# A change to a kernel

A Trainium2 kernel in Tile for eight cores. Each change is traced through the code before it is run; then its result is given, and at the end why.

## The inputs

From the reference program:

~~~python
D_MODEL = 1024
BATCH = 1
SEQ = 2048
DEPTH = 1
D_MIX = D_MODEL
D_POOL = D_MIX // 2
D_DN = D_MIX - D_POOL
POOL_WINDOWS = (2, 4, 8, 16)
N_POOL_GROUPS = len(POOL_WINDOWS)
POOL_GROUP = D_POOL // N_POOL_GROUPS
DN_HEAD_DIM = 128
DN_HEADS = D_DN // DN_HEAD_DIM
CONV_WIDTH = 4
CHUNK = 64
NORM_EPS = 1e-6
SPLIT_SIZES = (D_POOL, D_POOL, D_DN, D_DN, D_DN, D_DN, DN_HEADS, DN_HEADS)
D_IN = sum(SPLIT_SIZES)
kernel_name = "hymba_pool_gated_deltanet_block"
_drawn_inputs = setup_float32
def setup_float32(seed: int = 0) -> dict:
    key = jax.random.key(0)
    ks = jax.random.split(key, 12)
    f32 = jnp.float32
    x = jax.random.normal(ks[0], (BATCH, SEQ, D_MODEL), f32)
    norm_w = 1.0 + 0.02 * jax.random.normal(ks[1], (DEPTH, D_MODEL), f32)
    w_in = jax.random.normal(ks[2], (DEPTH, D_MODEL, D_IN), f32) * D_MODEL ** -0.5
    pool_w = jax.random.normal(ks[3], (DEPTH, N_POOL_GROUPS, POOL_GROUP, POOL_GROUP), f32) * POOL_GROUP ** -0.5
    pool_scale = 1.0 + 0.1 * jax.random.normal(ks[4], (DEPTH, D_POOL), f32)
    conv_w = jax.random.normal(ks[5], (DEPTH, CONV_WIDTH, 3 * D_DN), f32) * CONV_WIDTH ** -0.5
    a_log = jnp.log(jax.random.uniform(ks[6], (DEPTH, DN_HEADS), f32, 1.0, 16.0))
    dt = jnp.exp(jax.random.uniform(ks[7], (DEPTH, DN_HEADS), f32, np.log(1e-3), np.log(1e-1)))
    dt_bias = dt + jnp.log(-jnp.expm1(-dt))
    dn_norm_w = 1.0 + 0.02 * jax.random.normal(ks[8], (DEPTH, DN_HEAD_DIM), f32)
    w_out = jax.random.normal(ks[9], (DEPTH, D_MIX, D_MODEL), f32) * D_MIX ** -0.5
    final_norm_w = 1.0 + 0.02 * jax.random.normal(ks[10], (D_MODEL,), f32)
    return {"x": x, "norm_w": norm_w, "w_in": w_in, "pool_w": pool_w, "pool_scale": pool_scale,
            "conv_w": conv_w, "a_log": a_log, "dt_bias": dt_bias, "dn_norm_w": dn_norm_w,
            "w_out": w_out, "final_norm_w": final_norm_w}
def setup_float32(seed=0):
    import zlib
    import numpy as np
    out = dict(_drawn_inputs(seed))
    spreads = {}
    factors = {'norm_w': 3.425, 'dn_norm_w': 7.617, 'final_norm_w': 2.917}
    for name, (base, spread) in spreads.items():
        noise = np.random.default_rng([zlib.crc32(name.encode()), seed]).standard_normal(out[name].shape)
        drawn = base * np.exp(spread * noise) if base else spread * noise
        out[name] = __import__('jax').numpy.asarray(drawn.astype(out[name].dtype))
    for name, factor in factors.items():
        out[name] = (out[name] * factor).astype(out[name].dtype)
    return out
def setup_inputs():
    return {k: jnp.asarray(v).astype(jnp.bfloat16) for k, v in setup_float32(0).items()}
~~~

## The kernel

This version passes the check below.

~~~python
import numpy as np
import ml_dtypes
import concourse.bass as bass
from concourse import mybir
BF = mybir.dt.bfloat16
F32 = mybir.dt.float32
AF = mybir.ActivationFunctionType
OP = mybir.AluOpType
NT = 256
HALO = 16
W = NT + HALO
EPS = 1e-6
NH = 4
WINDOWS = (2, 4, 8, 16)
LEVELS = (2, 4, 8, 16, 32, 64)
def input_shard_spec():
    return {}
def _consts():
    i = np.arange(128)
    ident = np.eye(128)
    triu = (i[:, None] <= i[None, :]).astype(np.float32)
    slow = (i[:, None] > i[None, :]).astype(np.float32)
    ones = np.ones((128, 128))
    c = i[None, :]
    m1 = -((c % 2 == 1) & (i[:, None] == c - 1)).astype(np.float32)
    cols = [ident, triu, slow, ones, m1, m1.T]
    for b in LEVELS:
        c = np.array([x for x in range(128) if (x // b) % 2 == 1])
        cols.append(-(((i[:, None] // b) + 1) == (c[None, :] // b)).astype(np.float32))
    return np.concatenate(cols, axis=1).astype(ml_dtypes.bfloat16)
def _percore():
    t = np.ones((8, 128, 65), np.float32)
    for g, w in enumerate(WINDOWS):
        for s in range(16):
            t[0, :, g * 16 + s] = w / min(s + 1, w)
    t[0, :, 64] = 0.0
    return t
def kernel(tc, ins, outs):
    nc = tc.nc
    x, w_in, w_out = ins["x"], ins["w_in"], ins["w_out"]
    out = outs[0]
    cst = _consts()
    cst_d = nc.inline_tensor(cst, name="cst_tab")
    per_d = nc.inline_tensor(_percore(), name="per_tab")
    CW = cst.shape[1]
    from contextlib import ExitStack
    with ExitStack() as es:
        sb = es.enter_context(tc.sbuf_pool(name="sb", bufs=1))
        pp = es.enter_context(tc.psum_pool(name="pp", bufs=1))
        def S(shape, dt, name, tag=None):
            return sb.tile(shape, dt, name=name, tag=tag or name)
        def PA(shape=(128, 512), name="pa"):
            return pp.tile(list(shape), F32, name=name, tag="pa", bufs=2)
        def PB(shape=(128, 512), name="pb"):
            return pp.tile(list(shape), F32, name=name, tag="pb", bufs=3)
        def TL(name="tl"):
            return pp.tile([128, 512], F32, name=name, tag="tl", bufs=3)
        mm = nc.tensor.matmul
        act = nc.scalar.activation
        tt = nc.vector.tensor_tensor
        stt = nc.vector.scalar_tensor_tensor
        ts = nc.vector.tensor_scalar
        nc.scalar.preload_act_table_set("natural_log_exp_and_others")
        zt = S([128, 512], BF, "zt", "junk")
        nc.vector.memset(zt[:], 0.0)
        pw_ = PB(name="psw")
        for _ in range(12):
            mm(pw_[:, :], lhsT=zt[:, 0:128], rhs=zt[:, :], start=True, stop=True)
        cs = S([128, CW], BF, "cs")
        nc.scalar.dma_start(out=cs[:], in_=cst_d[:, :])
        def wload(c0, n, name, eng=None, parts=1):
            t = S([128, 8, n], BF, name)
            m = n // parts
            for i in range(parts):
                (eng or nc.sync).dma_start(out=t[:, :, i * m:(i + 1) * m],
                                           in_=w_in[0, :, c0 + i * m:c0 + (i + 1) * m].rearrange("(k p) c -> p k c", p=128))
            return t
        w_ba = wload(3072, 8, "w_ba", nc.scalar)
        adt = S([128, 2, NH], BF, "adt")
        nc.scalar.dma_start(out=adt[:, 0, :], in_=ins["a_log"][0, :].partition_broadcast(128))
        nc.scalar.dma_start(out=adt[:, 1, :], in_=ins["dt_bias"][0, :].partition_broadcast(128))
        pid = nc.sync.partition_id()
        xb = [S([128, 1024], BF, f"xb{t}") for t in range(2)]
        xh = S([HALO, 1024], BF, "xh")
        nc.sync.dma_start(out=xh[:], in_=x[0, bass.ds(((pid + 7) & 7) * NT + NT - HALO, HALO), :])
        for t in range(2):
            nc.sync.dma_start(out=xb[t][:], in_=x[0, bass.ds(pid * NT + t * 128, 128), :])
        pc = S([128, 65], F32, "pc")
        nc.sync.dma_start(out=pc[:], in_=per_d[bass.ds(pid, 1), :, :].rearrange("o p c -> (o p) c"))
        ident = cs[:, 0:128]
        triu = cs[:, 128:256]
        slow = cs[:, 256:384]
        ones = cs[:, 384:512]
        m1 = cs[:, 512:640]
        m1t = cs[:, 640:768]
        mlev = [cs[:, 768 + 64 * j: 832 + 64 * j] for j in range(6)]
        vr = S([56, 128], BF, "vr")
        vr2 = S([5, 128], BF, "vr2")
        nc.gpsimd.dma_start(out=vr[48:56, :], in_=ins["norm_w"][0, :].rearrange("(k p) -> k p", p=128))
        nc.gpsimd.dma_start(out=vr[0:48, :], in_=ins["conv_w"][0, :, :].rearrange("k (b p) -> (k b) p", p=128))
        nc.gpsimd.dma_start(out=vr2[0:4, :], in_=ins["pool_scale"][0, :].rearrange("(k p) -> k p", p=128))
        nc.gpsimd.dma_start(out=vr2[4:5, :], in_=ins["dn_norm_w"][0:1, :])
        w_k = wload(1536, 512, "w_k", None, 2)
        w_v = wload(2048, 512, "w_v")
        w_pu = wload(0, 512, "w_pu")
        w_q = wload(1024, 512, "w_q")
        w_dz = wload(2560, 512, "w_dz")
        w_pz = wload(512, 512, "w_pz")
        pw = S([128, 4, 128], BF, "pw")
        nc.sync.dma_start(out=pw[:], in_=ins["pool_w"][0, :, :, :].rearrange("g c d -> c g d"))
        w_o = S([128, 8, 1024], BF, "w_o")
        nc.sync.dma_start(out=w_o[:], in_=w_out[0, :, :].rearrange("(k p) c -> p k c", p=128))
        fnw = S([128, 1024], BF, "fnw")
        nc.sync.dma_start(out=fnw[:], in_=ins["final_norm_w"][:].partition_broadcast(128))
        epst = S([128, 4], F32, "epst")
        nc.vector.memset(epst[:, 0:1], EPS)
        nc.vector.memset(epst[:, 1:2], 1.0)
        nc.vector.memset(epst[:, 2:3], 128.0 * EPS * EPS)
        nc.vector.memset(epst[:, 3:4], 0.0)
        half = S([128, 8], F32, "half")
        nc.vector.memset(half[:], 0.5)
        psv = PB(name="psv")
        mm(psv[:, 0:56], lhsT=vr[:, :], rhs=cs[0:56, 0:56], start=True, stop=True)
        vec = S([128, 61], F32, "vec")
        nc.vector.tensor_copy(out=vec[:, 0:56], in_=psv[:, 0:56])
        convw = vec[:, 0:48]
        normw = vec[:, 48:56]
        pscale = vec[:, 56:60]
        dnw = vec[:, 60:61]
        ssq = S([128, 3], F32, "ssq")
        junk = S([128, 1024], BF, "junk")
        junk2 = S([128, 1024], BF, "junk2", "ob1")
        ssb = S([128, 3], F32, "ssb")
        lnv = S([128, 3], F32, "lnv")
        rstd = S([128, 3], F32, "rstd")
        dg = S([128, 3, 128], BF, "dg")
        for t, n, src in ((2, HALO, xh), (0, 128, xb[0]), (1, 128, xb[1])):
            act(junk[0:n, 0:512], src[0:n, 0:512], AF.Square, accum_out=ssq[0:n, t:t + 1])
            nc.vector.tensor_tensor_reduce(out=junk2[0:n, 0:512], in0=src[0:n, 512:1024], in1=src[0:n, 512:1024],
                                           scale=1.0 / 1024.0, scalar=EPS, op0=OP.mult, op1=OP.add,
                                           accum_out=ssb[0:n, t:t + 1])
            act(lnv[0:n, t:t + 1], ssq[0:n, t:t + 1], AF.Ln, bias=ssb[0:n, t:t + 1], scale=1.0 / 1024.0)
            act(rstd[0:n, t:t + 1], lnv[0:n, t:t + 1], AF.Exp, scale=-0.5)
            if t == 2:
                tt(out=rstd[0:n, 2:3], in0=rstd[0:n, 2:3], in1=pc[0:n, 64:65], op=OP.mult)
            ts(out=dg[0:n, t, 0:n], in0=cs[0:n, 0:n], scalar1=rstd[0:n, t:t + 1], scalar2=None, op0=OP.mult)
        xnT = S([128, 8, W], BF, "xnT")
        for t in range(2):
            for hf in range(2):
                ps = PA(name="psx")
                for k in range(4):
                    kk = hf * 4 + k
                    mm(ps[:, k * 128:(k + 1) * 128], lhsT=xb[t][:, kk * 128:(kk + 1) * 128],
                       rhs=dg[:, t, :], start=True, stop=True)
                if hf == 0 or t == 0:
                    tt(out=xnT[:, hf * 4:hf * 4 + 4, HALO + t * 128:HALO + (t + 1) * 128],
                       in0=ps[:, :].rearrange("p (k s) -> p k s", k=4),
                       in1=normw[:, hf * 4:hf * 4 + 4].unsqueeze(2).to_broadcast([128, 4, 128]), op=OP.mult)
                else:
                    for k in range(4):
                        act(xnT[:, 4 + k, HALO + t * 128:HALO + (t + 1) * 128], ps[:, k * 128:(k + 1) * 128],
                            AF.Copy, scale=normw[:, 4 + k:5 + k])
        ps = PA(name="psh")
        for k in range(8):
            mm(ps[:, k * HALO:(k + 1) * HALO], lhsT=xh[:, k * 128:(k + 1) * 128], rhs=dg[0:HALO, 2, 0:HALO],
               start=True, stop=True)
        tt(out=xnT[:, :, 0:HALO], in0=ps[:, 0:8 * HALO].rearrange("p (k s) -> p k s", k=8),
           in1=normw[:, 0:8].unsqueeze(2).to_broadcast([128, 8, HALO]), op=OP.mult)
        psb = PB(name="psba")
        for t in range(2):
            for k in range(8):
                mm(psb[:, t * 8:(t + 1) * 8], lhsT=xnT[:, k, HALO + t * 128:HALO + (t + 1) * 128],
                   rhs=w_ba[:, k, :], start=(k == 0), stop=(k == 7))
        ba = S([128, 2, 8], F32, "ba")
        nc.vector.tensor_copy(out=ba[:], in_=psb[:, 0:16].rearrange("p (t c) -> p t c", t=2))
        beta = S([128, 8], F32, "beta")
        b3 = beta[:, :].rearrange("p (t h) -> p t h", t=2)
        act(b3, ba[:, :, 0:4], AF.Exp, scale=-1.0)
        nc.vector.tensor_scalar_add(out=beta[:], in0=beta[:], scalar1=1.0)
        nc.vector.reciprocal(out=beta[:], in_=beta[:])
        z = S([128, 8], F32, "zdt")
        z3 = z[:, :].rearrange("p (t h) -> p t h", t=2)
        tt(out=z3, in0=ba[:, :, 4:8], in1=adt[:, 1:2, :].to_broadcast([128, 2, 4]), op=OP.add)
        za = S([128, 8], F32, "za")
        stt(out=za[:], in0=z[:], scalar=-1.0, in1=z[:], op0=OP.mult, op1=OP.max)
        act(za[:], za[:], AF.Exp, scale=-1.0)
        act(za[:], za[:], AF.Ln, bias=epst[:, 1:2])
        sp = S([128, 8], F32, "sp")
        stt(out=sp[:], in0=z[:], scalar=0.0, in1=za[:], op0=OP.max, op1=OP.add)
        ea = S([128, 4], F32, "ea")
        act(ea[:], adt[:, 0, :], AF.Exp)
        g = S([128, 8], BF, "g")
        stt(out=g[:, :].rearrange("p (t h) -> p t h", t=2), in0=sp[:, :].rearrange("p (t h) -> p t h", t=2),
            scalar=-1.0, in1=ea[:, :].unsqueeze(1).to_broadcast([128, 2, 4]), op0=OP.mult, op1=OP.mult)
        psg = PB(name="psg")
        mm(psg[:, 0:8], lhsT=triu, rhs=g[:], start=True, stop=True)
        mm(psg[:, 8:16], lhsT=ones, rhs=g[:], start=True, stop=True)
        mm(psg[:, 16:24], lhsT=slow, rhs=g[:], start=True, stop=True)
        edec = S([128, 24], F32, "edec")
        act(edec[:], psg[:, 0:24], AF.Exp)
        eg, dec, ekd = edec[:, 0:8], edec[:, 8:16], edec[:, 16:24]
        gm = S([128, 8, 128], BF, "gm")
        tt(out=gm[:], in0=slow.unsqueeze(1).to_broadcast([128, 8, 128]),
           in1=g[:, :].unsqueeze(2).to_broadcast([128, 8, 128]), op=OP.mult)
        dm = S([128, 8, 128], BF, "dm")
        egr = S([128, 8, 128], BF, "egr")
        for t in range(2):
            ps = PB(name="psd")
            for h in range(NH):
                mm(ps[:, h * 128:(h + 1) * 128], lhsT=gm[:, t * 4 + h, :], rhs=triu, start=True, stop=True)
            act(dm[:, t * 4:(t + 1) * 4, :], ps[:, :].rearrange("p (h c) -> p h c", h=4), AF.Exp)
            tt(out=dm[:, t * 4:(t + 1) * 4, :], in0=dm[:, t * 4:(t + 1) * 4, :],
               in1=triu.unsqueeze(1).to_broadcast([128, 4, 128]), op=OP.mult)
            ps = PB(name="pse")
            for h in range(NH):
                mm(ps[:, h * 128:(h + 1) * 128], lhsT=g[:, t * 4 + h:t * 4 + h + 1].to_broadcast([128, 128]),
                   rhs=triu, start=True, stop=True)
            last_exp = act(egr[:, t * 4:(t + 1) * 4, :], ps[:, :].rearrange("p (h c) -> p h c", h=4), AF.Exp)
        psv2 = PB(name="psv2")
        mm(psv2[:, 0:5], lhsT=vr2[:, :], rhs=cs[0:5, 0:5], start=True, stop=True)
        nc.vector.tensor_copy(out=vec[:, 56:61], in_=psv2[:, 0:5])
        cd = S([128, 48, 128], BF, "cd")
        for b in (4, 5, 6, 7, 8, 9, 10, 11, 0, 1, 2, 3):
            cv = cd[:, :, :].rearrange("p (k b) c -> p k b c", k=4)[:, :, b, :]
            wv = convw.rearrange("p (k b) -> p k b", k=4)[:, :, b]
            nc.gpsimd.tensor_tensor(out=cv, in0=ident.unsqueeze(1).to_broadcast([128, 4, 128]),
                                    in1=wv.unsqueeze(2).to_broadcast([128, 4, 128]), op=OP.mult)
        deci = S([128, 8, 128], BF, "deci")
        nc.gpsimd.tensor_tensor(out=deci[:], in0=ident.unsqueeze(1).to_broadcast([128, 8, 128]),
                                in1=dec.unsqueeze(2).to_broadcast([128, 8, 128]), op=OP.mult)
        def project(wt, blk, off, n, ps, c0=0):
            for k in range(8):
                mm(ps[:, c0:c0 + n], lhsT=wt[:, k, blk * 128:(blk + 1) * 128], rhs=xnT[:, k, off:off + n],
                   start=(k == 0), stop=(k == 7))
        def qkv(wt, cb, name, evac):
            pre = sb.tile([128, 4, 260], BF, name=name + "_pre", tag="pre", bufs=2)
            res = S([128, 4, NT], BF, name)
            for hp in range(2):
                for h in (2 * hp, 2 * hp + 1):
                    ps = PA(name="psp")
                    project(wt, h, HALO - 4, 260, ps)
                    if evac == "v" or (evac == "m" and h % 2):
                        nc.vector.tensor_copy(out=pre[:, h, :], in_=ps[:, 0:260])
                    else:
                        nc.scalar.copy(out=pre[:, h, :], in_=ps[:, 0:260])
                ps = PB(name="psc")
                for j in range(2):
                    h = 2 * hp + j
                    for k in range(4):
                        mm(ps[:, j * 256:(j + 1) * 256], lhsT=cd[:, k * 12 + cb + h, :],
                           rhs=pre[:, h, 1 + k:1 + k + 256], start=(k == 0), stop=(k == 3))
                with tc.issue_after(last_exp.ins):
                    act(res[:, 2 * hp:2 * hp + 2, :], ps[:, :].rearrange("p (h s) -> p h s", h=2), AF.Silu)
            return res
        kT = qkv(w_k, 4, "kT", "v")
        ksq = S([128, 4, NT], BF, "ksq")
        for hp in range(2):
            tt(out=ksq[:, 2 * hp:2 * hp + 2, :], in0=kT[:, 2 * hp:2 * hp + 2, :], in1=kT[:, 2 * hp:2 * hp + 2, :], op=OP.mult)
        pss = PB(name="pss")
        for t in range(2):
            for h in range(NH):
                mm(pss[:, t * 4 + h:t * 4 + h + 1], lhsT=ksq[:, h, t * 128:(t + 1) * 128], rhs=ones[:, 0:1],
                   start=True, stop=True)
        sse = S([128, 8], F32, "sse")
        nc.vector.tensor_scalar_add(out=sse[:], in0=pss[:, 0:8], scalar1=EPS)
        kn = S([128, 8], F32, "kn")
        nc.gpsimd.tensor_tensor(out=kn[:], in0=sse[:], in1=half[:], op=OP.pow)
        am = S([128, 8], F32, "am")
        nc.vector.reciprocal(out=am[:], in_=sse[:])
        tt(out=am[:], in0=am[:], in1=beta[:], op=OP.mult)
        kds = S([128, 8], F32, "kds")
        tt(out=kds[:], in0=am[:], in1=ekd, op=OP.mult)
        da = S([128, 8, 128], BF, "da")
        for t in range(2):
            tt(out=da[:, t * 4:(t + 1) * 4, :], in0=dm[:, t * 4:(t + 1) * 4, :],
               in1=am[:, t * 4:(t + 1) * 4].unsqueeze(2).to_broadcast([128, 4, 128]), op=OP.mult)
        P_, Q_, A_, N_, RT = [], [], [], [], []
        for t in range(2):
            P_.append(S([128, 4, 128], BF, f"P{t}"))
            Q_.append(S([128, 4, 128], BF, f"Q{t}"))
            A_.append(S([128, 4, 128], BF, f"A{t}"))
            N_.append(S([128, 4, 128], BF, f"N{t}"))
            RT.append([S([128, 4, 128], BF, f"RT{t}_{b}") for b in LEVELS])
            for r in RT[t]:
                nc.vector.memset(r[:], 0.0)
        def split(ap, b, which):
            return ap.rearrange("p h (j two b) -> p h j two b", two=2, b=b)[:, :, :, which, :]
        for t in range(2):
            ps = PB(name="pskk")
            for h in range(NH):
                kk = kT[:, h, t * 128:(t + 1) * 128]
                mm(ps[:, h * 128:(h + 1) * 128], lhsT=kk, rhs=kk, start=True, stop=True)
            tt(out=N_[t][:], in0=ps[:, :].rearrange("p (h c) -> p h c", h=4), in1=da[:, t * 4:(t + 1) * 4, :],
               op=OP.mult)
            ps = PB(name="psnt")
            for h in range(NH):
                mm(ps[:, h * 128:(h + 1) * 128], lhsT=N_[t][:, h, :], rhs=ident, start=True, stop=True)
            nc.scalar.copy(out=A_[t][:], in_=ps[:, :].rearrange("p (h c) -> p h c", h=4))
            tt(out=P_[t][:], in0=N_[t][:], in1=m1.unsqueeze(1).to_broadcast([128, 4, 128]), op=OP.mult)
            tt(out=P_[t][:], in0=P_[t][:], in1=ident.unsqueeze(1).to_broadcast([128, 4, 128]), op=OP.add)
            tt(out=Q_[t][:], in0=A_[t][:], in1=m1t.unsqueeze(1).to_broadcast([128, 4, 128]), op=OP.mult)
            tt(out=Q_[t][:], in0=Q_[t][:], in1=ident.unsqueeze(1).to_broadcast([128, 4, 128]), op=OP.add)
        vT = qkv(w_v, 8, "vT", "s")
        def c64(ps, t, b):
            return ps[:, t * 256:(t + 1) * 256].rearrange("p (h j b) -> p h j b", h=4, b=b)
        for li, b in enumerate(LEVELS):
            nj = 64 // b
            ps = TL("psr")
            psp = TL("psp2")
            psq = TL("psq2") if b < 64 else None
            for t in range(2):
                for h in range(NH):
                    mm(c64(ps, t, b)[:, h, :, :], lhsT=A_[t][:, h, :],
                       rhs=split(P_[t][:], b, 1)[:, h, :, :], start=True, stop=True)
                tt(out=split(RT[t][li][:], b, 1), in0=c64(ps, t, b),
                   in1=mlev[li].rearrange("p (j b) -> p j b", b=b).unsqueeze(1).to_broadcast([128, 4, nj, b]),
                   op=OP.mult)
            for t in range(2):
                rt = RT[t][li]
                for h in range(NH):
                    mm(c64(psp, t, b)[:, h, :, :], lhsT=Q_[t][:, h, :],
                       rhs=split(rt[:], b, 1)[:, h, :, :], start=True, stop=True)
                if b < 64:
                    for h in range(NH):
                        o = c64(psq, t, b)[:, h, :, :]
                        mm(o, lhsT=ident, rhs=split(Q_[t][:], b, 0)[:, h, :, :], start=True, stop=False)
                        mm(o, lhsT=rt[:, h, :], rhs=split(Q_[t][:], b, 0)[:, h, :, :], start=False, stop=True)
                tt(out=split(P_[t][:], b, 1), in0=c64(psp, t, b), in1=split(P_[t][:], b, 1), op=OP.add)
                if psq is not None:
                    nc.scalar.copy(out=split(Q_[t][:], b, 0), in_=c64(psq, t, b))
        kv = [S([128, 4, 256], BF, f"kv{t}") for t in range(2)]
        kd = [S([128, 4, 128], BF, f"kd{t}") for t in range(2)]
        qks = [S([128, 4, 128], BF, f"qks{t}") for t in range(2)]
        qe = [S([128, 4, 128], BF, f"qe{t}") for t in range(2)]
        wu = [S([128, 4, 256], BF, f"wu{t}") for t in range(2)]
        def bc(v, t):
            return v[:, t * 4:(t + 1) * 4].unsqueeze(2).to_broadcast([128, 4, 128])
        for t in range(2):
            ps = PB(name="pskt")
            for h in range(NH):
                mm(ps[:, h * 128:(h + 1) * 128], lhsT=kT[:, h, t * 128:(t + 1) * 128], rhs=ident, start=True, stop=True)
            p3 = ps[:, :].rearrange("p (h c) -> p h c", h=4)
            tt(out=kv[t][:, :, 0:128], in0=p3, in1=bc(eg, t), op=OP.mult)
            tt(out=kd[t][:], in0=p3, in1=bc(kds, t), op=OP.mult)
            ps = PB(name="psvt")
            for h in range(NH):
                mm(ps[:, h * 128:(h + 1) * 128], lhsT=vT[:, h, t * 128:(t + 1) * 128], rhs=ident, start=True, stop=True)
            tt(out=kv[t][:, :, 128:256], in0=ps[:, :].rearrange("p (h c) -> p h c", h=4), in1=bc(kn, t), op=OP.mult)
        for t in range(2):
            for hp in range(2):
                ps = PB(name="pswu")
                for j in range(2):
                    h = 2 * hp + j
                    mm(ps[:, j * 256:(j + 1) * 256], lhsT=P_[t][:, h, :], rhs=kv[t][:, h, :], start=True, stop=True)
                o, i_ = wu[t][:, 2 * hp:2 * hp + 2, :], ps[:, :].rearrange("p (h c) -> p h c", h=2)
                if hp == 0:
                    nc.scalar.copy(out=o, in_=i_)
                else:
                    nc.vector.tensor_copy(out=o, in_=i_)
        A0 = S([128, 4, 128], BF, "A0")
        A1T = S([128, 4, 128], BF, "A1T")
        B0 = S([128, 4, 128], BF, "B0")
        GT = [S([128, 4, 128], BF, f"GT{t}") for t in range(2)]
        G1P = S([128, 4, 128], BF, "G1P")
        mb = S([128, 4, 256], BF, "mb")
        ps = PB(name="psa0")
        for h in range(NH):
            mm(ps[:, h * 128:(h + 1) * 128], lhsT=kd[0][:, h, :], rhs=wu[0][:, h, 0:128], start=True, stop=True)
        tt(out=A0[:], in0=deci[:, 0:4, :], in1=ps[:, :].rearrange("p (h c) -> p h c", h=4), op=OP.subtract)
        ps = PB(name="psa1")
        for h in range(NH):
            mm(ps[:, h * 128:(h + 1) * 128], lhsT=wu[1][:, h, 0:128], rhs=kd[1][:, h, :], start=True, stop=True)
        tt(out=A1T[:], in0=deci[:, 4:8, :], in1=ps[:, :].rearrange("p (h c) -> p h c", h=4), op=OP.subtract)
        ps = PB(name="psb0")
        for h in range(NH):
            mm(ps[:, h * 128:(h + 1) * 128], lhsT=kd[0][:, h, :], rhs=wu[0][:, h, 128:256], start=True, stop=True)
        nc.scalar.copy(out=B0[:], in_=ps[:, :].rearrange("p (h c) -> p h c", h=4))
        ps = PB(name="psm")
        for h in range(NH):
            mm(ps[:, h * 128:(h + 1) * 128], lhsT=A0[:, h, :], rhs=A1T[:, h, :], start=True, stop=True)
        nc.scalar.copy(out=mb[:, :, 0:128], in_=ps[:, :].rearrange("p (h c) -> p h c", h=4))
        ps = PB(name="psb")
        for h in range(NH):
            o = ps[:, h * 128:(h + 1) * 128]
            mm(o, lhsT=A1T[:, h, :], rhs=B0[:, h, :], start=True, stop=False)
            mm(o, lhsT=kd[1][:, h, :], rhs=wu[1][:, h, 128:256], start=False, stop=True)
        nc.vector.tensor_copy(out=mb[:, :, 128:256], in_=ps[:, :].rearrange("p (h c) -> p h c", h=4))
        allmb = S([128, 8, 1024], BF, "allmb")
        G8 = [list(range(8))]
        with tc.collective(replica_groups=G8, shared_outs=[allmb[:]], sems=1) as cc:
            inc = cc.remote_dma_broadcast_einops(allmb[:], mb[:].rearrange("p h c -> p (h c)"),
                                                 remote_sem=cc.sems[0], repeat="R p f -> S p R f")
            cc.wait_inc(cc.sems[0], inc, acquire=[allmb[:]])
        u = S([128, 4, W], F32, "u")
        s2 = S([128, 4, W], F32, "s2")
        s4 = S([128, 4, W], F32, "s4")
        s8 = S([128, 2, W], F32, "s8", "w_v")
        s16 = S([128, 1, W], F32, "s16")
        for gi in range(4):
            ps = PA(name="psu")
            project(w_pu, gi, 0, W, ps)
            nc.vector.tensor_copy(out=u[:, gi, :], in_=ps[:, 0:W])
        pa = nc.gpsimd.tensor_tensor
        pa(out=s2[:, :, 1:W], in0=u[:, :, 1:W], in1=u[:, :, 0:W - 1], op=OP.add)
        pa(out=s4[:, 1:4, 3:W], in0=s2[:, 1:4, 3:W], in1=s2[:, 1:4, 1:W - 2], op=OP.add)
        pa(out=s8[:, :, 7:W], in0=s4[:, 2:4, 7:W], in1=s4[:, 2:4, 3:W - 4], op=OP.add)
        pa(out=s16[:, :, 15:W], in0=s8[:, 1:2, 15:W], in1=s8[:, 1:2, 7:W - 8], op=OP.add)
        wins = [s2[:, 0, :], s4[:, 1, :], s8[:, 0, :], s16[:, 0, :]]
        mix = S([128, 4, NT], BF, "mix", "egr")
        yp = S([128, 4, NT], BF, "yp", "gm")
        for gi, w in enumerate(WINDOWS):
            pa(out=wins[gi][:, 16:32], in0=wins[gi][:, 16:32], in1=pc[:, gi * 16:(gi + 1) * 16], op=OP.mult)
            stt(out=mix[:, gi, :], in0=wins[gi][:, HALO:W], scalar=1.0 / w, in1=u[:, gi, HALO:W],
                op0=OP.mult, op1=OP.subtract)
        qT = qkv(w_q, 0, "qT", "s")
        qsq = S([128, 4, NT], BF, "qsq")
        nc.gpsimd.tensor_tensor(out=qsq[:], in0=qT[:], in1=qT[:], op=OP.mult)
        for t in range(2):
            ps = PB(name="psqk")
            for h in range(NH):
                mm(ps[:, h * 128:(h + 1) * 128], lhsT=kT[:, h, t * 128:(t + 1) * 128],
                   rhs=qT[:, h, t * 128:(t + 1) * 128], start=True, stop=True)
            tt(out=qks[t][:], in0=ps[:, :].rearrange("p (h c) -> p h c", h=4), in1=da[:, t * 4:(t + 1) * 4, :], op=OP.mult)
            tt(out=qe[t][:], in0=qT[:, :, t * 128:(t + 1) * 128], in1=egr[:, t * 4:(t + 1) * 4, :], op=OP.mult)
        for t in range(2):
            ps = PB(name="psgt")
            for h in range(NH):
                mm(ps[:, h * 128:(h + 1) * 128], lhsT=wu[t][:, h, 0:128], rhs=qks[t][:, h, :], start=True, stop=True)
            tt(out=GT[t][:], in0=qe[t][:], in1=ps[:, :].rearrange("p (h c) -> p h c", h=4), op=OP.subtract)
        ps = PB(name="psg1")
        for h in range(NH):
            mm(ps[:, h * 128:(h + 1) * 128], lhsT=A0[:, h, :], rhs=GT[1][:, h, :], start=True, stop=True)
        nc.scalar.copy(out=G1P[:], in_=ps[:, :].rearrange("p (h c) -> p h c", h=4))
        sdz = S([128, 4, NT], BF, "sdz", "ksq")
        spz = S([128, 4, NT], BF, "spz", "dm")
        for wt, dst in ((w_dz, sdz), (w_pz, spz)):
            for hp in range(2):
                ps = PA(name="psz")
                for j in range(2):
                    project(wt, 2 * hp + j, HALO, 256, ps, c0=j * 256)
                last_silu = act(dst[:, 2 * hp:2 * hp + 2, :], ps[:, :].rearrange("p (h s) -> p h s", h=2), AF.Silu)
        with tc.issue_after(last_silu.ins):
            tail_table = nc.scalar.preload_act_table_set("natural_log_exp_and_others")
        for gp in range(2):
            ps = PA(name="psmx")
            for j in range(2):
                mm(ps[:, j * 256:(j + 1) * 256], lhsT=pw[:, 2 * gp + j, :], rhs=mix[:, 2 * gp + j, :], start=True, stop=True)
            for j in range(2):
                gi = 2 * gp + j
                stt(out=yp[:, gi, :], in0=ps[:, j * 256:(j + 1) * 256], scalar=pscale[:, gi:gi + 1], in1=spz[:, gi, :],
                    op0=OP.mult, op1=OP.mult)
        sall = S([128, 8, 512], BF, "sall", "w_q")
        nc.vector.memset(sall[:, 0, :], 0.0)
        am3 = allmb[:, :, :].rearrange("p r (h c) -> p r h c", h=4)
        sa4 = sall[:, :, :].rearrange("p r (h c) -> p r h c", h=4)
        nc.vector.tensor_copy(out=sa4[:, 1, :, :], in_=am3[:, 0, :, 128:256])
        for j in range(1, 7):
            ps = TL("psst")
            for hp in range(2):
                for h in (2 * hp, 2 * hp + 1):
                    mm(ps[:, h * 128:(h + 1) * 128], lhsT=am3[:, j, h, 0:128], rhs=sa4[:, j, h, :], start=True, stop=True)
                tt(out=sa4[:, j + 1, 2 * hp:2 * hp + 2, :], in0=ps[:, hp * 256:(hp + 1) * 256].rearrange("p (h c) -> p h c", h=2),
                   in1=am3[:, j, 2 * hp:2 * hp + 2, 128:256], op=OP.add)
        st = S([128, 4, 128], BF, "st")
        vpid = nc.vector.partition_id()
        nc.vector.tensor_copy(out=st[:, :, :].rearrange("p h c -> p (h c)").unsqueeze(1), in_=sall[:, bass.ds(vpid, 1), :])
        yd = [S([128, 4, 128], BF, f"yd{t}", f"RT{t}_2") for t in range(2)]
        og = [S([128, 4, 128], BF, f"og{t}", f"RT{t}_4") for t in range(2)]
        osq = [S([128, 4, 128], BF, f"osq{t}", f"RT{t}_8") for t in range(2)]
        rr = [S([128, 4, 128], BF, f"rr{t}", f"RT{t}_16") for t in range(2)]
        lr = [S([128, 4, 128], F32, f"lr{t}") for t in range(2)]
        C1 = 128.0 * EPS
        for t in range(2):
            ps = PB(name="pso")
            for h in range(NH):
                o = ps[:, h * 128:(h + 1) * 128]
                mm(o, lhsT=wu[t][:, h, 128:256], rhs=qks[t][:, h, :], start=True, stop=False)
                if t == 1:
                    mm(o, lhsT=B0[:, h, :], rhs=GT[1][:, h, :], start=False, stop=False)
                mm(o, lhsT=st[:, h, :], rhs=(GT[0] if t == 0 else G1P)[:, h, :], start=False, stop=True)
            o3 = ps[:, :].rearrange("p (h c) -> p h c", h=4)
            act(osq[t][:], o3, AF.Square, scale=float((1.0 / 128.0 / C1) ** 0.5))
            stt(out=og[t][:], in0=o3, scalar=dnw, in1=sdz[:, :, t * 128:(t + 1) * 128], op0=OP.mult, op1=OP.mult)
            ps2 = PB(name="psn")
            for h in range(NH):
                o = ps2[:, h * 128:(h + 1) * 128]
                mm(o, lhsT=ones, rhs=qsq[:, h, t * 128:(t + 1) * 128], start=True, stop=False)
                mm(o, lhsT=ones, rhs=osq[t][:, h, :], start=False, stop=True)
            with tc.issue_after(tail_table.ins):
                act(lr[t][:], ps2[:, :].rearrange("p (h c) -> p h c", h=4), AF.Ln, bias=epst[:, 2:3], scale=C1)
            act(rr[t][:], lr[t][:], AF.Exp, scale=-0.5)
            tt(out=yd[t][:], in0=og[t][:], in1=rr[t][:], op=OP.mult)
        fs = S([128, 4], F32, "fs")
        fb = S([128, 2], F32, "fb")
        fr = S([128, 2], F32, "fr")
        zb = [S([128, 1024], BF, f"zb{t}", f"N{t}") for t in range(2)]
        hbuf = [S([128, 1024], BF, f"ob{t}") for t in range(2)]
        gath = [S([128, 8, 1024], BF, f"gath{t}", "allmb" if t else "cd") for t in range(2)]
        for t in range(2):
            for cf in range(2):
                ps = PA(name="psf") if t == 0 else TL("psf")
                mm(ps[:, :], lhsT=ident, rhs=xb[t][:, cf * 512:(cf + 1) * 512], start=True, stop=False)
                for k in range(8):
                    lt = yp[:, k, t * 128:(t + 1) * 128] if k < 4 else yd[t][:, k - 4, :]
                    mm(ps[:, :], lhsT=lt, rhs=w_o[:, k, cf * 512:(cf + 1) * 512], start=False, stop=(k == 7))
                act(junk[:, cf * 512:(cf + 1) * 512], ps[:, :], AF.Square, scale=1.0 / 32.0,
                    accum_out=fs[:, 2 * t + cf:2 * t + cf + 1])
                tt(out=zb[t][:, cf * 512:(cf + 1) * 512], in0=ps[:, :], in1=fnw[:, cf * 512:(cf + 1) * 512], op=OP.mult)
                if cf == 0:
                    nc.vector.tensor_scalar_add(out=fb[:, t:t + 1], in0=fs[:, 2 * t:2 * t + 1], scalar1=EPS)
            act(fr[:, t:t + 1], fs[:, 2 * t + 1:2 * t + 2], AF.Ln, bias=fb[:, t:t + 1])
            act(fr[:, t:t + 1], fr[:, t:t + 1], AF.Exp, scale=-0.5)
            ts(out=hbuf[t][:], in0=zb[t][:], scalar1=fr[:, t:t + 1], scalar2=None, op0=OP.mult)
            with tc.collective(replica_groups=G8, shared_outs=[gath[t][:]], sems=1) as cc:
                inc = cc.remote_dma_broadcast_einops(gath[t][:], hbuf[t][:], remote_sem=cc.sems[0],
                                                     repeat="R p f -> S p R f")
                cc.wait_inc(cc.sems[0], inc, acquire=[gath[t][:]])
            nc.sync.dma_start(out=out[0, :, :].rearrange("(r t p) c -> t p r c", t=2, p=128)[t], in_=gath[t][:])
~~~

## The check

Each version is built for the chip and then run in the instruction-level simulator with its race detector on. The run must end, and the outputs must be finite and agree with the reference within bounds. A version can fail by a data race, a semaphore race, a deadlock, NaN or inf, wrong values, a read of memory that it has not written, or a refusal by the build. The simulator fills memory that was never written with NaN and refuses most reads of bytes that still belong to an earlier tile. Tile gives a tile its slot at its first write; tiles of one tag take their slots in the order in which the code first writes them, while other ready work may be reordered; a deadlock over slots is found when the kernel is built.

## Change 1, to the kernel above

~~~diff
--- before.py
+++ after.py
@@ -2,6 +2,8 @@
 import ml_dtypes
 import concourse.bass as bass
 from concourse import mybir
+from concourse.libnrt import PhysicalAddress, logical_to_physical_core_id
+from concourse.kernels.custom_comms.operand import get_peer_info
 BF = mybir.dt.bfloat16
 F32 = mybir.dt.float32
 AF = mybir.ActivationFunctionType
@@ -496,6 +498,9 @@
         zb = [S([128, 1024], BF, f"zb{t}", f"N{t}") for t in range(2)]
         hbuf = [S([128, 1024], BF, f"ob{t}") for t in range(2)]
         gath = [S([128, 8, 1024], BF, f"gath{t}", "allmb" if t else "cd") for t in range(2)]
+        es2 = ExitStack()
+        def pa_of(logical):
+            return PhysicalAddress.from_phys(logical_to_physical_core_id(logical))
         for t in range(2):
             for cf in range(2):
                 ps = PA(name="psf") if t == 0 else TL("psf")
@@ -511,8 +516,22 @@
             act(fr[:, t:t + 1], fs[:, 2 * t + 1:2 * t + 2], AF.Ln, bias=fb[:, t:t + 1])
             act(fr[:, t:t + 1], fr[:, t:t + 1], AF.Exp, scale=-0.5)
             ts(out=hbuf[t][:], in0=zb[t][:], scalar1=fr[:, t:t + 1], scalar2=None, op0=OP.mult)
-            with tc.collective(replica_groups=G8, shared_outs=[gath[t][:]], sems=1) as cc:
-                inc = cc.remote_dma_broadcast_einops(gath[t][:], hbuf[t][:], remote_sem=cc.sems[0],
-                                                     repeat="R p f -> S p R f")
-                cc.wait_inc(cc.sems[0], inc, acquire=[gath[t][:]])
-            nc.sync.dma_start(out=out[0, :, :].rearrange("(r t p) c -> t p r c", t=2, p=128)[t], in_=gath[t][:])
+            if t == 0:
+                cc = es2.enter_context(tc.collective(replica_groups=G8, shared_outs=[gath[0][:], gath[1][:]], sems=2))
+            for arm in tc.SwitchCoreId([mybir.EngineType.Pool], n=128):
+                rank = arm.logical % 8
+                base = arm.logical - rank
+                def route(r):
+                    return get_peer_info(pa_of(base + r), pa_of(base))
+                if rank == 0:
+                    if t == 0:
+                        cc.wait_entry_barrier(synchronizes=[gath[0][:]])
+                    cc.wait_inc(cc.sems[t], sum(bin(route(r).peer_dma_mask).count("1") for r in range(1, 8)), acquire=[gath[t][:]])
+                else:
+                    to = route(rank)
+                    cc.remote_dma(gath[t][:, rank, :], hbuf[t][:], remote_sem=cc.sems[t], pid=to.peer_pid, routing_id=to.peer_routing_id,
+                                  dma_engine_mask=to.peer_dma_mask)
+            o4 = out[0, :, :].rearrange("(r t p) c -> t p r c", t=2, p=128)[t]
+            nc.sync.dma_start(out=o4[:, 0, :], in_=hbuf[t][:])
+            nc.sync.dma_start(out=o4[:, 1:8, :], in_=gath[t][:, 1:8, :])
+        es2.close()
~~~

### Trace

1. The diff, in order.
- Two imports: `PhysicalAddress` with `logical_to_physical_core_id`, and `get_peer_info`.
- `es2 = ExitStack()` and `pa_of`: Python helpers, no tile. `ExitStack` is already imported inside `kernel`.
- The two per-`t` broadcast collectives go, with their two `wait_inc`s. One collective is entered at `t == 0`, with `shared_outs=[gath[0][:], gath[1][:]]` and `sems=2`, and stays open until `es2.close()`.
- A `SwitchCoreId` on Pool with 128 arms: rank 0 waits, ranks 1 to 7 send `hbuf[t]` into `gath[t][:, rank, :]`.
- The single store of `gath[t]` becomes two stores: `o4[:, 0, :]` from `hbuf[t]`, and `o4[:, 1:8, :]` from `gath[t][:, 1:8, :]`.

2. Names and shapes. `pa` stays the alias of `nc.gpsimd.tensor_tensor`, and `pa_of` does not shadow it. `route` is defined and used inside the same arm, so late binding of `base` does no harm. `hbuf[t][:]` is [128, 1024] and `gath[t][:, rank, :]` is [128, 1024]. `o4` is [128, 8, 1024], so `o4[:, 0, :]` matches `hbuf[t]` and `o4[:, 1:8, :]` matches [128, 7, 1024]. All are bf16 and in range for ranks 1 to 7.

3. Arms by hand. Logical 0 gives rank 0, base 0. Logical 3 gives rank 3, base 0. Logical 127 gives rank 7, base 120. On an eight-core run, only arms 0 to 7 are taken. Can arm 3 and arm 0 disagree on a route? Arm 3 uses `route(3)`, that is `get_peer_info(pa_of(3), pa_of(0))`; arm 0 sums the popcounts of `route(1)` to `route(7)` with the same arguments. Sender mask and receiver count come from the same call.

4. Semaphore totals. If each engine in the mask posts one increment, rank 0 waits for exactly the sum of engine counts, which is the full number. The Trainium skill's DMA page says that only the full count means that all data landed, and warns against two in-flight transfers sharing one semaphore with a partial threshold. Here `cc.sems[0]` serves `t == 0` and `cc.sems[1]` serves `t == 1`, and each wait is for every sender. No early completion of the second round can fill the first count. How `remote_dma` counts its own increments is not printed, so the unit per engine is left unclosed, though nothing printed contradicts it.

5. The removed waits. Before, every core ran `cc.wait_inc(cc.sems[0], inc, acquire=[gath[t][:]])` after a broadcast in which every core received all eight blocks. Now only the arm with `if rank == 0` executes a `wait_inc`. Ranks 1 to 7 execute only `cc.remote_dma`, whose destination is named by `pid=to.peer_pid` and the routing id of base, which is rank 0. So no core other than rank 0 receives bytes.

6. Readiness at rank 0. Could a sender write `gath[1]` on rank 0 while `allmb` is still read there? The collective lists both tiles in `shared_outs`. The old `allmb` users are the `psst` chain and the `sall` copies, which precede `st` and hence `pso`, `yd` and `hbuf[0]` on the same core; another core could be earlier. That order must come from the entry handshake, since the sender does not see rank 0's progress. Rank 0 calls `cc.wait_entry_barrier(synchronizes=[gath[0][:]])` only because it sends nothing. The body of `tc.collective` is not printed. The listing of both tiles speaks for coverage, but does not prove it.

7. The slots. `gath[0]` has tag `cd`, last read by the `psc` matmuls of `qkv(w_q, 0, ...)`. `gath[1]` has tag `allmb`, last read in the `psst` loop. Tags and sizes are unchanged: `allmb` is 8 × 1024 × 2 = 16384 bytes per partition, as is `gath[1]`; `cd` is 48 × 128 × 2 = 12288, and its slot takes the larger size already. Both earlier tiles have all their reads before the collective in code order, so no slot cycle is visible. `gath[1]` may claim its slot one iteration sooner; its last old reader still precedes `yd[0]`.

8. Reads of the new stores. `hbuf[t]` is written by `ts(out=hbuf[t][:], ...)` on every core, so the first store reads written bytes. On rank 0, block 0 of `gath[t]` is never filled, and the second store starts at 1, so that hole is not read. Blocks 1 to 7 there come after the `wait_inc` with `acquire=[gath[t][:]]`. Rank 0 is consistent.

9. The same stores on rank 3. The lines `nc.sync.dma_start(out=o4[:, 1:8, :], in_=gath[t][:, 1:8, :])` stand outside the `SwitchCoreId` loop, so all cores issue them. Who writes `gath[0][:, 1:8, :]` on rank 3? Its own `remote_dma` writes rank 0's memory. The senders 1, 2, 4 to 7 also name base. The old broadcast is deleted, and no memset of `gath` exists. Nobody writes those bytes on rank 3 under that name.

10. What lies there. On rank 3, the `gath[0]` slot holds `cd`, the diagonal convolution weights, plus any tail of the slot past 12288 bytes, up to 16384, which no `cd` write reached. The `gath[1]` slot holds `allmb`, the gathered state blocks. The store at `t == 0` therefore asks for bytes of an earlier tile and for a never-written tail. The declared dependency through the rank-0 arm orders the store at build time, but that arm does not run on rank 3.

11. Does the output matter there? Even past the read, rank 3's `o4[:, 0, :]` would get rank 3's own `hbuf`, not rank 0's rows. That design supposes that only rank 0's output is compared. Which core is compared is not printed. The read itself takes place on seven cores whichever output is compared.

12. Weighing. Rank 0's path looks sound, subject to the unseen handshake and increment unit. The fault that is certain on every schedule is the unconditional store of `gath[t][:, 1:8, :]` on ranks 1 to 7, met first at `t == 0` over `cd`'s bytes. Wrong output on those cores would come after it. A pass remains possible if the collective marks `shared_outs` as owned and only rank 0 is compared. The forecast is a refused read of stale or unwritten memory.

Verdict before the run: it reads memory that it has not written, or goes out of bounds (chance of passing: 36 in 100).

### Result

The version read memory that it had not written, or went out of bounds.

~~~text
concourse.bass_interp.WorkerFailure: Worker process crashed during simulation: 3 (exit code 1)
Worker 3 raised RuntimeError: Attempt to read data for sbuf tensor gath0_1213 (id: 128) accessed memory that's potentially conflicting with
- cd_304 (line 53, id: 47)
~~~

## Trying a fix

Steps 9 and 10 found it: on worker 3, `gath0_1213` (id 128) is read by the unconditional block 1:8 store while `cd_304` (line 53, id 47) still owns the bytes. Only rank 0 may issue that store, so it belongs in rank 0's arm, for both rounds.

~~~diff
--- before.py
+++ after.py
@@ -519,4 +519,5 @@
             if t == 0:
                 cc = es2.enter_context(tc.collective(replica_groups=G8, shared_outs=[gath[0][:], gath[1][:]], sems=2))
+            o4 = out[0, :, :].rearrange("(r t p) c -> t p r c", t=2, p=128)[t]
             for arm in tc.SwitchCoreId([mybir.EngineType.Pool], n=128):
                 rank = arm.logical % 8
@@ -528,10 +529,9 @@
                         cc.wait_entry_barrier(synchronizes=[gath[0][:]])
                     cc.wait_inc(cc.sems[t], sum(bin(route(r).peer_dma_mask).count("1") for r in range(1, 8)), acquire=[gath[t][:]])
+                    nc.gpsimd.dma_start(out=o4[:, 1:8, :], in_=gath[t][:, 1:8, :])
                 else:
                     to = route(rank)
                     cc.remote_dma(gath[t][:, rank, :], hbuf[t][:], remote_sem=cc.sems[t], pid=to.peer_pid, routing_id=to.peer_routing_id,
                                   dma_engine_mask=to.peer_dma_mask)
-            o4 = out[0, :, :].rearrange("(r t p) c -> t p r c", t=2, p=128)[t]
             nc.sync.dma_start(out=o4[:, 0, :], in_=hbuf[t][:])
-            nc.sync.dma_start(out=o4[:, 1:8, :], in_=gath[t][:, 1:8, :])
         es2.close()
~~~

Ranks 1 to 7 no longer read `gath`. In rank 0's arm the store depends on that arm's announced count and reads only blocks 1 to 7. It is issued from Pool, the one engine the switch names, and no sender needs a later step of rank 0's Pool. Open risks: the increment unit of `remote_dma`, the handshake's cover for `gath[1]`, and a comparison of outputs on cores that now leave blocks 1 to 7 unwritten. A pass is somewhat more likely than not. Chance of passing: 62 in 100.

The patched version passed the check.

The run confirms that the stale read is gone from both rounds and that the counts and the entry handshake held in the simulator; the patched version was not run on a chip. The patch cures the fault: ranks 1 to 7 no longer issue the store. It gives up blocks 1 to 7 of `o4` on those ranks, and rank 0's Pool queue now holds the store behind the gather. The printed code shows no other place.

## Why change 1 failed

The rule that decides the case comes from the check: the simulator refuses most reads of bytes that still belong to an earlier tile, and this store's read is one of them. Before the change the broadcast filled all eight blocks of `gath[t]` on every core. The `wait_inc` in rank 0's arm only declares a count, and the join pads it for the other arms, so the store passes its wait there although no data was sent, and at `t == 0` it reads bytes that still belong to `cd`.

On a chip those cores would store leftover bytes instead; whether anyone uses their output is not printed.

The trace in hindsight. The forecast was right, and for the right cause. Step 9 decided it, by asking who writes `gath[0][:, 1:8, :]` on rank 3, and step 10 found what lies there.

Step 5, "executes a `wait_inc`", is false: the call only declares a count, and the later store waits for it. Step 4's "rank 0 waits for exactly the sum" holds of that store; the `wait_inc` itself holds nothing. Step 1's "rank 0 waits", taken as a wait for the senders' data, is false of the arm for the same reason.

Step 10's "that arm does not run on rank 3" is true of the arm, but is no reason that the declared dependency fails there: the join pads the other arms, so the store passes its wait.

Steps 4 and 6 leave the unit of `remote_dma` and the entry handshake open. The patched version keeps both and passes with the race detector on, which bears them out in the simulator. Step 11's compared core is still not printed, but the patched version passes although ranks 1 to 7 never write blocks 1 to 7 of their output.

To carry over. When an all-core broadcast becomes a send to one rank, list for every other rank who writes each block that a store outside the switch still reads. A count padded at the join lets such a store run but puts no data there.
